# A change to a kernel

A Trainium2 kernel in Tile for eight cores. Each change is traced through the code before it is run; then its result is given, and at the end why.

## The inputs

From the reference program:

~~~python
D_MODEL = 1024
BATCH = 1
SEQ = 1024
DEPTH = 1
N_HEADS = 16
HEAD_DIM = 64
MIX_WIDTH = N_HEADS * HEAD_DIM
N_MIXERS = 2
SB_Q_BLOCK = 128
MOBA_BLOCK = 256
MOBA_TOPK = 3
MOBA_Q_CHUNK = 32
REL_BUCKETS = 32
REL_MAX_DIST = 128
LN_EPS = 1e-5
DEEPNORM_ALPHA = (2.0 * DEPTH) ** 0.25
DEEPNORM_BETA = (8.0 * DEPTH) ** -0.25
NEG_INF = -1e30
kernel_name = "hybrid_stickbreak_moba_deepnorm"
_drawn_inputs = setup_float32
def setup_float32(seed: int = 0) -> dict:
    key = jax.random.key(0)
    kx, kin, kout, kg, kb, kr = jax.random.split(key, 6)
    x = jax.random.normal(kx, (BATCH, SEQ, D_MODEL), jnp.float32)
    w_in = jax.random.normal(kin, (DEPTH, D_MODEL, 4 * MIX_WIDTH), jnp.float32) * D_MODEL ** -0.5
    w_out = (jax.random.normal(kout, (DEPTH, MIX_WIDTH, D_MODEL), jnp.float32)
             * MIX_WIDTH ** -0.5 * DEEPNORM_BETA)
    ln_g = 1.0 + 0.02 * jax.random.normal(kg, (DEPTH, D_MODEL), jnp.float32)
    ln_b = 0.02 * jax.random.normal(kb, (DEPTH, D_MODEL), jnp.float32)
    rel_table = 0.2 * jax.random.normal(kr, (REL_BUCKETS, N_HEADS), jnp.float32)
    return {"x": x, "w_in": w_in, "w_out": w_out, "ln_g": ln_g, "ln_b": ln_b,
            "rel_table": rel_table}
def setup_float32(seed=0):
    import zlib
    import numpy as np
    out = dict(_drawn_inputs(seed))
    spreads = {}
    factors = {}
    for name, (base, spread) in spreads.items():
        noise = np.random.default_rng([zlib.crc32(name.encode()), seed]).standard_normal(out[name].shape)
        drawn = base * np.exp(spread * noise) if base else spread * noise
        out[name] = __import__('jax').numpy.asarray(drawn.astype(out[name].dtype))
    for name, factor in factors.items():
        out[name] = (out[name] * factor).astype(out[name].dtype)
    return out
def setup_inputs():
    return {k: jnp.asarray(v).astype(jnp.bfloat16) for k, v in setup_float32(0).items()}
~~~

## The kernel

This version passes the check below.

~~~python
from contextlib import ExitStack
import concourse.bass as bass
import concourse.tile as tile
from concourse import mybir
from concourse.kernels.custom_comms.operand import DstId, remote_transfer
from concourse.libnrt import PhysicalAddress, logical_to_physical_core_id
from concourse.replica_groups import get_dma_mask_from_physical
F32 = mybir.dt.float32
BF = mybir.dt.bfloat16
AF = mybir.ActivationFunctionType
ALU = mybir.AluOpType
ET = mybir.EngineType
ALPHA = 2.0 ** 0.25
EPS = 1e-5 / ALPHA ** 2
ON_PE = (2, 3)
CORES = [list(range(8))]
GROUPS = [(256, 512), (0, 256), (768, 1024), (512, 768)]
def input_shard_spec():
    return {}
def kernel(tc, ins, outs):
    nc = tc.nc
    x, w_in, w_out = ins["x"], ins["w_in"], ins["w_out"]
    out = outs[0]
    PS = bass.MemoryType.PSUM
    NG = len(GROUPS)
    with ExitStack() as es:
        cp = es.enter_context(tc.tile_pool(name="const", bufs=1))
        wp = es.enter_context(tc.tile_pool(name="work", bufs=1))
        ep = es.enter_context(tc.tile_pool(name="wexp", bufs=7))
        pp = es.enter_context(tc.tile_pool(name="psum", bufs=1, space=PS))
        dp = es.enter_context(tc.tile_pool(name="dram", bufs=1, space=bass.MemoryType.DRAM))
        uid = [0]
        def bank(i, shape, dt, name):
            uid[0] += 1
            return pp.tile(shape, dt, name=f"{name}{uid[0]}", offset=2048 * i)
        es.enter_context(tc.manual_schedule(engines={ET.PE, ET.Activation, ET.Pool, ET.SP, ET.DVE}))
        ident = cp.tile([128, 128], BF, name="ident")
        negone = cp.tile([128, 128], BF, name="negone")
        negtri = cp.tile([128, 128], BF, name="negtri")
        ones1 = cp.tile([128, 128], BF, name="ones1")
        eps = cp.tile([128, 1], F32, name="eps")
        warm = cp.tile([128, 512], BF, name="warm")
        nc.vector.memset(warm[:], 0.0)
        nc.vector.memset(ones1[:], 1.0)
        nc.vector.memset(negone[:], -1.0)
        nc.vector.memset(eps[:], EPS)
        nhalf = cp.tile([128, 1], F32, name="nhalf")
        nc.vector.memset(nhalf[:], -0.5)
        nc.gpsimd.affine_select(out=ident[:], in_=ones1[:], pattern=[[1, 128]], base=0,
                                channel_multiplier=-1, compare_op=ALU.is_equal, fill=0.0)
        nc.gpsimd.affine_select(out=negtri[:], in_=negone[:], pattern=[[-1, 128]], base=0,
                                channel_multiplier=1, compare_op=ALU.is_ge, fill=0.0)
        big = cp.tile([128, 4, 128], BF, name="big")
        keep = cp.tile([128, 4, 128], BF, name="keep")
        nc.vector.memset(big[:], 1e30)
        nc.gpsimd.affine_select(out=keep[:], in_=big[:], pattern=[[0, 4], [1, 128]], base=0,
                                channel_multiplier=-1, compare_op=ALU.is_gt, fill=0.0)
        wps = bank(0, [128, 512], F32, "wps")
        for _ in range(5):
            nc.tensor.matmul(wps[:], lhsT=warm[:, :128], rhs=warm[:], start=True, stop=True)
        xs = wp.tile([128, 2, 1024], BF, name="xs")
        xo = wp.tile([96, 1024], BF, name="xo")
        w = wp.tile([128, 4, 8, 128], BF, name="w")
        wo = wp.tile([128, 8, 4, 258], BF, name="wo")
        wv = w_in[0].rearrange("(c p) (t e) -> t p c e", p=128, t=4)
        dma = nc.sync.dma_start
        for r in range(2):
            dma(out=xs[:, r, :], in_=x[0][128 * r:128 * r + 128])
        pid = nc.sync.partition_id()
        apid = nc.scalar.partition_id()
        for i, (eng, p) in enumerate(((nc.scalar, apid), (nc.scalar, apid), (nc.sync, pid))):
            eng.dma_start(out=xo[32 * i:32 * i + 32, :], in_=x[0][bass.ds(p * 32 + 256 * (i + 1), 32), :])
        def load_w(t, parts=1):
            n = 8 // parts
            for i in range(parts):
                dma(out=w[:, t, n * i:n * i + n], in_=wv[t][:, n * i:n * i + n, bass.ds(pid * 128, 128)])
        load_w(0, 2)
        load_w(1, 2)
        split = []
        for a, b in GROUPS:
            rows = (b - a) // 8
            split.append((rows, 128 // rows))
        tot = {}
        for rows, nq in sorted(set(split)):
            fold_id = cp.tile([128, rows], F32, name=f"fid{nq}")
            nc.vector.tensor_reduce(out=fold_id[:], in_=ident[:].rearrange("p (k r) -> p r k", k=nq),
                                    axis=mybir.AxisListType.X, op=ALU.add)
            tot[nq] = cp.tile([128, 128], F32, name=f"tot{nq}")
            for q in range(nq):
                nc.vector.tensor_scalar(tot[nq][:, rows * q:rows * (q + 1)], fold_id[:], 1.0 / 1024, None, ALU.mult)
        mine, ev, ob, og = [], [], [], []
        for (a, b), (rows, nq) in zip(GROUPS, split):
            mine.append(wp.tile([128, 8, rows], BF, name=f"mine{a}"))
            ev.append(wp.tile([128, 8, rows], BF, name=f"ev{a}"))
            ob.append(wp.tile([128, 1024 // nq], BF, name=f"ob{a}"))
            og.append(wp.tile([rows, 7, 1024], BF, name=f"og{a}"))
        out_sems = [(2 * g + 1, 2 * NG + 3 + g) for g in range(NG)]
        done = 3 * NG + 3
        mx = wp.tile([128, 96, 8], BF, name="mx")
        xg = [wp.tile([128, 256, 8], BF, name=f"xg{i}") for i in range(3)]
        cc = es.enter_context(tc.collective(replica_groups=CORES, sems=3 * NG + 4,
                                            shared_outs=[t[:] for t in ev + og + xg]))
        xT = [wp.tile([128, 4, 256], BF, name=f"xT{i}") for i in range(2)]
        qT = wp.tile([128, 1024], BF, name="qT")
        kT = wp.tile([128, 1024], BF, name="kT")
        gT = wp.tile([128, 1024], F32, name="gT")
        V = wp.tile([128, 8, 128], BF, name="V")
        nacc, nz = [0], [0]
        acc_at = [4]
        deferred = []
        def flush(n=1):
            for _ in range(min(n, len(deferred))):
                deferred.pop(0)()
        def acc_tile(shape, name):
            nacc[0] += 1
            return bank(acc_at[0] + nacc[0] % 2, shape, F32, name)
        def transpose_rb(r, hf):
            cols = slice(128 * r, 128 * r + 128)
            pT = bank(4 + 2 * r + hf, [128, 4, 128], BF, "pT")
            for i in range(4):
                dc = 4 * hf + i
                nc.tensor.transpose(pT[:, i, :], xs[:, r, 128 * dc:128 * dc + 128], ident[:])
            (nc.vector.tensor_copy if hf == 0 else nc.scalar.copy)(xT[hf][:, :, cols], pT[:])
        def transpose_own():
            for hf in range(2):
                pT = bank(2 + hf, [128, 4, 96], BF, "pO")
                for i in range(4):
                    dc = 4 * hf + i
                    nc.tensor.transpose(pT[:, i, :], xo[:, 128 * dc:128 * dc + 128], ident[0:96, 0:96])
                (nc.vector.tensor_copy if hf == 0 else nc.scalar.copy)(
                    mx[:, :, 4 * hf:4 * hf + 4], pT[:].rearrange("p d r -> p r d"))
            incs = []
            for i in range(3):
                incs.append(cc.remote_dma_broadcast_einops(
                    xg[i][:].rearrange("p (r j) d -> p r (j d)", r=8),
                    mx[:, 32 * i:32 * i + 32, :].rearrange("p j d -> p (j d)"),
                    remote_sem=cc.sems[2 * NG + i], repeat="R p f -> S p R f"))
            for i in range(3):
                cc.wait_inc(cc.sems[2 * NG + i], incs[i], acquire=[xg[i][:]])
        def xcols(p, dc):
            return xT[dc // 4][:, dc % 4, :] if p == 0 else xg[p - 1][:, :, dc]
        def xblock(r, dc):
            p, o = r // 2, r % 2
            return xT[dc // 4][:, dc % 4, 128 * o:128 * o + 128] if p == 0 else xg[p - 1][:, 128 * o:128 * o + 128, dc]
        def proj_T(t, dst, scale, p):
            acc = acc_tile([128, 256], "acc")
            for dc in range(8):
                nc.tensor.matmul(acc[:], lhsT=w[:, t, dc, :], rhs=xcols(p, dc), start=dc == 0, stop=dc == 7)
            nc.vector.tensor_scalar(dst[:, 256 * p:256 * p + 256], acc[:], scale, None, ALU.mult)
            flush()
        def proj_V(p):
            acc = acc_tile([128, 2, 128], "accv")
            for i in range(2):
                for dc in range(8):
                    nc.tensor.matmul(acc[:, i, :], lhsT=xblock(2 * p + i, dc), rhs=w[:, 2, dc, :],
                                     start=dc == 0, stop=dc == 7)
            nc.vector.tensor_scalar(V[:, 2 * p:2 * p + 2, :], acc[:], 0.5 / ALPHA, None, ALU.mult)
            flush()
        def proj_G(p):
            proj_T(3, gT, 1.0, p)
        def proj_QK(p):
            proj_T(0, qT, 0.125, p)
            proj_T(1, kT, 1.0, p)
        def span(c, kb):
            lo = max(128 * kb, 512 * c)
            return lo, 512 * (c + 1) - lo
        sp, fold = {}, {}
        def softplus_steps(c, slots, at=None):
            work = []
            for kbs in slots:
                zt = bank((0, 2, 6)[nz[0] % 3] if at is None else at, [128, 2, 512], F32, "zs")
                nz[0] += 1
                off = 0
                for kb in kbs:
                    lo, n = span(c, kb)
                    for h in range(2):
                        nc.tensor.matmul(zt[:, h, off:off + n], lhsT=kT[64 * h:64 * h + 64, 128 * kb:128 * kb + 128],
                                         rhs=qT[64 * h:64 * h + 64, lo:lo + n], start=off == 0, stop=True,
                                         skip_group_check=True)
                    off += n
                work.append((kbs, zt, off))
            for kbs, zt, cols in work:
                s = wp.tile([128, 2, cols], BF, name=f"sp{c}_{kbs[0]}")
                nc.scalar.activation(s[:], zt[:, :, :cols], AF.Softplus)
                folds, off = [], 0
                for kb in kbs:
                    n = span(c, kb)[1]
                    if kb >= 4 * c:
                        nc.gpsimd.affine_select(out=s[:, :, off:off + 128], in_=s[:, :, off:off + 128],
                                                pattern=[[0, 2], [1, 128]], base=0, channel_multiplier=-1,
                                                compare_op=ALU.is_gt, fill=0.0)
                    sp[c, kb] = (s, off)
                    if kb > 0:
                        folds.append((c, kb, s, off, n))
                    off += n
                if folds:
                    deferred.append(lambda folds=folds: [fold_step(*f) for f in folds])
        def fold_step(c, kb, s, off, n):
            t = wp.tile([128, n], BF, name=f"fold{c}_{kb}")
            cols = slice(off, off + n)
            nc.vector.tensor_tensor(t[0:64, :], s[0:64, 0, cols], s[64:128, 0, cols], ALU.add)
            nc.vector.tensor_tensor(t[64:128, :], s[64:128, 1, cols], s[0:64, 1, cols], ALU.add)
            if kb < 4 * c + 3:
                prev = fold[c, kb]
                pn = prev.shape[1]
                nc.vector.tensor_tensor(t[:, n - pn:], t[:, n - pn:], prev[:], ALU.add)
            fold[c, kb - 1] = t
        wsum = cp.tile([128, 8], F32, name="wsum")
        wsj = wp.tile([128, 4, 256], BF, name="wsj")
        def row_sum_act(R):
            nc.scalar.activation(wsj[:], wo[:, R, :, 0:256], AF.Copy, accum_out=wsum[:, R:R + 1])
        def row_sum_dve(R):
            nc.vector.tensor_scalar(wsj[:], wo[:, R, :, 0:256], 1.0, None, ALU.mult, ALU.add,
                                    accum_out=wsum[:, R:R + 1])
        def row_sums_pool(a, b):
            add = nc.gpsimd.tensor_tensor
            t = wp.tile([128, b - a, 256], F32, name="wst")
            add(t[:], wo[:, a:b, 0, 0:256], wo[:, a:b, 1, 0:256], ALU.add)
            add(t[:], t[:], wo[:, a:b, 2, 0:256], ALU.add)
            add(t[:], t[:], wo[:, a:b, 3, 0:256], ALU.add)
            n = 128
            while n > 1:
                add(t[:, :, 0:n], t[:, :, 0:n], t[:, :, n:2 * n], ALU.add)
                n //= 2
            add(wsum[:, a:b], t[:, :, 0], t[:, :, 1], ALU.add)
        def mean_columns():
            hl = cp.tile([128, 8, 2], BF, name="whl")
            nc.gpsimd.tensor_scalar(wsum[:], wsum[:], 1.0 / 1024, None, ALU.mult)
            nc.gpsimd.tensor_copy(hl[:, :, 0], wsum[:])
            nc.gpsimd.tensor_tensor(hl[:, :, 1], wsum[:], hl[:, :, 0], ALU.subtract)
            for q in range(4):
                nc.gpsimd.tensor_copy(wo[:, :, q, 256:258], hl[:])
        xmn = cp.tile([128, NG], F32, name="xmn")
        px = cp.tile([128, NG], F32, name="px")
        def residual_sums():
            for g in range(NG):
                nc.vector.tensor_reduce(out=px[:, g:g + 1], in_=xres[g][:, :1024 // split[g][1]], axis=mybir.AxisListType.X, op=ALU.add)
        def residual_means():
            d = dp.tile([128, NG], F32, name="pxd")
            dma(out=d[:], in_=px[:])
            pxg = cp.tile([128, 4, NG], F32, name="pxg")
            for q in range(4):
                dma(out=pxg[32 * q:32 * q + 32], in_=d[:].rearrange("(q p) g -> p q g", q=4))
            return pxg
        def residual_means2(pxg):
            nc.vector.tensor_reduce(out=xmn[:], in_=pxg[:].rearrange("p q g -> p g q"),
                                    axis=mybir.AxisListType.X, op=ALU.add)
            nc.vector.tensor_scalar(xmn[:], xmn[:], -1.0 / 1024, None, ALU.mult)
        transpose_rb(0, 0)
        transpose_rb(0, 1)
        transpose_rb(1, 0)
        transpose_own()
        transpose_rb(1, 1)
        proj_QK(0)
        nc.vector.tensor_copy(w[0:1, 2, 0, 0:1], qT[0:1, 0:1])
        load_w(2, 2)
        load_w(3, 2)
        for R in range(8):
            dma(out=wo[:, R, :, 0:256], in_=w_out[0][128 * R:128 * R + 128, :].rearrange("p (q f) -> p q f", q=4))
        xres = []
        for a, b in GROUPS:
            rows = (b - a) // 8
            nq = 128 // rows
            xr = wp.tile([128, 1024 // nq + 2], BF, name=f"xr{a}")
            nc.gpsimd.memset(xr[:, 1024 // nq:], 0.0)
            dma(out=xr[:, :1024 // nq], in_=x[0][bass.ds(pid * rows + a, rows), :].rearrange("r (q f) -> q r f", q=nq))
            xres.append(xr)
        lngb = {}
        for rows, nq in sorted(set(split)):
            f = 1024 // nq
            lg = cp.tile([128, f], BF, name=f"lg{nq}")
            lb = cp.tile([128, f], BF, name=f"lb{nq}")
            for t, src in ((lg, ins["ln_g"]), (lb, ins["ln_b"])):
                for q in range(nq):
                    dma(out=t[rows * q:rows * (q + 1), :], in_=src[0:1, f * q:f * (q + 1)].broadcast_to([rows, f]))
            lngb[nq] = (lg, lb)
        proj_QK(1)
        proj_T(0, qT, 0.125, 2)
        softplus_steps(0, [(3, 2), (1,), (0,)])
        proj_T(1, kT, 1.0, 2)
        proj_QK(3)
        proj_V(3)
        softplus_steps(1, [(7, 6), (5,), (4,)])
        row_sum_act(0)
        row_sum_act(1)
        row_sums_pool(2, 5)
        proj_V(2)
        proj_V(1)
        proj_G(3)
        softplus_steps(1, [(3,), (2,), (1,)])
        proj_G(2)
        proj_G(1)
        softplus_steps(1, [(0,)], at=0)
        gate = wp.tile([128, 1024], F32, name="gate")
        th = wp.tile([128, 1024], F32, name="th")
        def make_tanh(a, b):
            nc.scalar.activation(th[:, a:b], gT[:, a:b], AF.Tanh, scale=0.5)
        def slots(g):
            return [(g, kb) for kb in range(GROUPS[g][1] // 128 - 2, -1, -2)]
        def geometry(g, k0):
            a, b = GROUPS[g]
            res, off = [], 0
            for kb in (k0, k0 + 1):
                lo = max(128 * kb, a)
                res.append((kb, lo, b - lo, off))
                off += b - lo
            return res, off
        ne = [0]
        def logits(batch, hook=None):
            zs = []
            for g, k0 in batch:
                a, b = GROUPS[g]
                c = a // 512
                zt = bank((2, 6, 4)[ne[0] % 3], [128, 2, 512], F32, "ze")
                ne[0] += 1
                zs.append(zt)
                geo, cols = geometry(g, k0)
                for kb, lo, n, off in geo:
                    for h in range(2):
                        hp = slice(64 * h, 64 * h + 64)
                        nc.tensor.matmul(zt[:, h, off:off + n], lhsT=kT[hp, 128 * kb:128 * kb + 128],
                                         rhs=qT[hp, lo:lo + n], start=off == 0, stop=False, skip_group_check=True)
                for kb, lo, n, off in geo:
                    clo = max(lo, 128 * (kb + 1))
                    if clo < b:
                        ft = fold[c, kb]
                        co = clo - (512 * (c + 1) - ft.shape[1])
                        for h in range(2):
                            hp = slice(64 * h, 64 * h + 64)
                            nc.tensor.matmul(zt[:, h, off + clo - lo:off + n], lhsT=negone[hp, :],
                                             rhs=ft[hp, co:co + b - clo], start=False, stop=False,
                                             skip_group_check=True)
            res = []
            for (g, k0), zt in zip(batch, zs):
                a, b = GROUPS[g]
                c = a // 512
                geo, cols = geometry(g, k0)
                for kb, lo, n, off in geo:
                    st, so = sp[c, kb]
                    so += lo - span(c, kb)[0]
                    for h in range(2):
                        nc.tensor.matmul(zt[:, h, off:off + n], lhsT=negtri[:], rhs=st[:, h, so:so + n],
                                         start=False, stop=off > 0, skip_group_check=True)
                if hook is not None:
                    hook()
                wt = ep.tile([128, 2, 512], BF, name="wt", tag="wt")
                nc.scalar.activation(wt[:, :, :cols], zt[:, :, :cols], AF.Exp)
                res.append((g, k0, wt))
            return res
        oaccs = {}
        def masks(items):
            for g, k0, wt in items:
                if k0 * 128 >= GROUPS[g][0]:
                    for _, _, _, off in geometry(g, k0)[0]:
                        nc.vector.tensor_tensor(wt[:, :, off:off + 128], wt[:, :, off:off + 128], keep[:, 0:2, :],
                                                ALU.min)
        def make_gate(a, b):
            nc.vector.scalar_tensor_tensor(gate[:, a:b], th[:, a:b], 1.0, gT[:, a:b], ALU.add, ALU.mult)
        def av(items):
            for g, k0, wt in items:
                a, b = GROUPS[g]
                if g not in oaccs:
                    oaccs[g] = bank((0, 1, 0, 6)[g], [128, 256], F32, "oacc")
                oacc = oaccs[g]
                geo, _ = geometry(g, k0)
                for kb, lo, n, off in reversed(geo):
                    first = kb == b // 128 - 1
                    pieces = [(0, 128), (128, n - 128)] if kb * 128 >= a and not first else [(0, n)]
                    for po, m in pieces:
                        o = lo - a + po
                        for h in range(2):
                            nc.tensor.matmul(oacc[64 * h:64 * h + 64, o:o + m], lhsT=V[:, kb, 64 * h:64 * h + 64],
                                             rhs=wt[:, h, off + po:off + po + m], start=first, stop=kb == 0,
                                             skip_group_check=True)
                if k0 == 0:
                    send_rows(g, oacc)
        def send_rows(g, oacc):
            a, b = GROUPS[g]
            nc.vector.tensor_tensor(mine[g][:].rearrange("p s f -> p (s f)"), oacc[:, :b - a],
                                    gate[:, a:b], ALU.mult)
            inc = cc.remote_dma_broadcast_einops(ev[g][:], mine[g][:], remote_sem=cc.sems[2 * g],
                                                 rearrange="R p S f -> S p R f", local_sem=cc.sems[done])
            cc.wait_inc(cc.sems[2 * g], inc, acquire=[ev[g][:]])
        ys, hs, sqs, pms, rss = {}, {}, {}, {}, {}
        def residual(g, bk):
            first = g not in ys
            if first:
                ys[g] = bank(bk, [128, 512], F32, "y")[:, 0:258]
            nc.tensor.matmul(ys[g], lhsT=ident[:], rhs=xres[g][:], start=first, stop=False, skip_group_check=True)
        def out_proj(g, bk, steps=range(8)):
            rows, nq = split[g]
            first = g not in ys
            if first:
                ys[g] = bank(bk, [128, 512], F32, "y")[:, 0:258]
            for R in steps:
                for q in range(nq):
                    nc.tensor.matmul(ys[g][rows * q:rows * (q + 1), :], lhsT=ev[g][:, R, :],
                                     rhs=wo[:, R, q, :], start=R == 0 and first, stop=R == 7,
                                     tile_position=(0, rows * q), skip_group_check=g in ON_PE)
        def stats(g):
            a, b = GROUPS[g]
            rows, nq = split[g]
            f = 1024 // nq
            y = ys[g]
            nm = cp.tile([128, 1], F32, name=f"nm{a}")
            nj = cp.tile([128, 2], F32, name=f"nj{a}")
            nc.vector.tensor_scalar(nj[:], y[:, f:f + 2], -1.0, xmn[:, g:g + 1], ALU.mult, ALU.add, accum_out=nm[:])
            if g in ON_PE:
                h = y[:, 0:f]
            else:
                ht = wp.tile([128, f], F32, name=f"h{a}")
                h = ht[:]
                nc.vector.tensor_tensor(h, xres[g][:, 0:f], y[:, 0:f], ALU.add)
            sq = wp.tile([128, f], F32, name=f"sq{a}")
            ss = cp.tile([128, 1], F32, name=f"ss{a}")
            nc.scalar.activation(sq[:], h, AF.Square, bias=nm[:], accum_out=ss[:])
            hs[g], sqs[g] = (h, nm), ss
        def variance(g, bk):
            pms[g] = bank(bk, [128, 512], F32, "pm")[:, 0:1]
            nc.tensor.matmul(pms[g], lhsT=tot[split[g][1]][:], rhs=sqs[g][:], start=True, stop=True)
        def deviation(g):
            rss[g] = cp.tile([128, 1], F32, name=f"sd{GROUPS[g][0]}")
            nc.scalar.activation(rss[g][:], pms[g], AF.Sqrt, bias=eps[:])
        def center(g):
            h, nm = hs[g]
            c = wp.tile([128, h.shape[1]], F32, name=f"hc{GROUPS[g][0]}")
            nc.vector.scalar_tensor_tensor(c[:], h, nm[:], lngb[split[g][1]][0][:], ALU.add, ALU.mult)
            hs[g] = c
        def rstd(g):
            vv = cp.tile([128, 1], F32, name="vv")
            rss[g] = cp.tile([128, 1], F32, name="rs")
            nc.vector.tensor_scalar(vv[:], pms[g], EPS, None, ALU.add)
            nc.gpsimd.tensor_tensor(rss[g][:], vv[:], nhalf[:], ALU.pow)
        def sqrt_table():
            sj = cp.tile([128, 1], F32, name="sj")
            nc.scalar.activation(sj[:], eps[:], AF.Sqrt)
        def recip(g):
            nc.vector.reciprocal(rss[g][:], rss[g][:])
        def final_scale(g):
            lb = lngb[split[g][1]][1]
            nc.vector.scalar_tensor_tensor(ob[g][:], hs[g][:], rss[g][:], lb[:], ALU.mult, ALU.add)
        def part(mask, q, n):
            bits = [i for i in range(16) if mask >> i & 1]
            return sum(1 << i for i in bits[q::n])
        sends = []
        def rows_out(g, parts, queue=ET.SP):
            (a, b), (rows, nq) = GROUPS[g], split[g]
            f = 1024 // nq
            edges = [sum(parts[:k]) for k in range(len(parts) + 1)]
            sends.append(len(parts))
            store = (nc.scalar if queue == ET.Activation else nc.sync).dma_start
            for arm in tc.SwitchCoreId(sorted({ET.Pool, ET.SP, queue}, key=str)):
                me = arm.logical % 8
                phys = [logical_to_physical_core_id(arm.logical - me + r, arm.node_id_4) for r in range(8)]
                cores = [get_dma_mask_from_physical(p, phys[0]) for p in phys]
                dst = PhysicalAddress.from_phys(phys[0], node_id=arm.node_id_4)
                sems = [cc.sems[i] for i in out_sems[g]]
                for k, (lo, hi) in enumerate(zip(edges, edges[1:])):
                    if me:
                        cc.remote_dma_fused([
                            remote_transfer(dst_ids=[DstId(rid=dst.rid, pnc=dst.pnc)],
                                            dma_engine_mask=part(cores[me], q - lo, hi - lo),
                                            remote_sem=sems[k].sem, src=ob[g][rows * q:rows * (q + 1), :],
                                            dst=og[g][:, me - 1, f * q:f * (q + 1)])
                            for q in range(lo, hi)], local_sem=cc.sems[done])
                if g == NG - 1:
                    inc = NG * nc.gpsimd.remote_dma_broadcast_local_sem_inc
                    if me:
                        inc += sum(sends) * cores[me].bit_count()
                    cc.wait_inc(cc.sems[done], inc, acquire_for_writing=[t[:] for t in (mine + ob if me else mine)],
                                block_collective=True)
                if me == 0:
                    def own():
                        (nc.gpsimd if g > 1 else nc.sync).dma_start(out=out[0, a:a + rows, :].rearrange("r (q f) -> q r f", q=nq), in_=ob[g][:])
                    own()
                    for k, (lo, hi) in enumerate(zip(edges, edges[1:])):
                        cols = slice(f * lo, f * hi)
                        cc.wait_inc(sems[k], sum(m.bit_count() for m in cores[1:]), acquire=[og[g][:, :, cols]])
                        ov = out[0, a + rows:b, cols].rearrange("(r p) f -> p r f", p=rows)
                        store(out=ov, in_=og[g][:, :, cols])
        A, B, C, D = [slots(g) for g in range(4)]
        w0 = logits(A + B)
        acc_at[0] = 0
        row_sum_dve(5)
        row_sum_dve(6)
        proj_G(0)
        proj_V(0)
        flush(8)
        masks(w0)
        residual_sums()
        make_tanh(0, 512)
        row_sum_act(7)
        mean_columns()
        w1 = logits(C[:3])
        make_gate(0, 512)
        av(w0)
        masks(w1)
        make_tanh(512, 1024)
        w2 = logits([C[3], D[0], D[1]])
        pxg = residual_means()
        make_gate(512, 1024)
        residual_means2(pxg)
        out_proj(0, 1)
        stats(0)
        w3 = logits(D[2:])
        residual(2, 5)
        residual(3, 7)
        sqrt_table()
        out_proj(1, 4, range(4))
        variance(0, 1)
        masks(w2)
        center(0)
        rstd(0)
        av(w1)
        av(w2[:1])
        out_proj(1, 4, range(4, 8))
        stats(1)
        final_scale(0)
        rows_out(0, (4,))
        av(w2[1:])
        av(w3)
        center(1)
        out_proj(2, 5, range(4))
        variance(1, 4)
        out_proj(2, 5, range(4, 8))
        deviation(1)
        recip(1)
        stats(2)
        final_scale(1)
        rows_out(1, (2, 2))
        out_proj(3, 7, range(6))
        out_proj(3, 7, range(6, 8))
        center(2)
        variance(2, 2)
        deviation(2)
        stats(3)
        recip(2)
        final_scale(2)
        rows_out(2, (2, 2))
        variance(3, 3)
        deviation(3)
        center(3)
        recip(3)
        final_scale(3)
        rows_out(3, (2, 2), ET.Activation)
~~~

## The check

Each version is built for the chip and then run in the instruction-level simulator with its race detector on. The run must end, and the outputs must be finite and agree with the reference within bounds. A version can fail by a data race, a semaphore race, a deadlock, NaN or inf, wrong values, a read of memory that it has not written, or a refusal by the build. The simulator fills memory that was never written with NaN and refuses most reads of bytes that still belong to an earlier tile. Tile gives a tile its slot at its first write; tiles of one tag take their slots in the order in which the code first writes them, while other ready work may be reordered; a deadlock over slots is found when the kernel is built.

## Change 1, to the kernel above

~~~diff
--- before.py
+++ after.py
@@ -234,7 +234,13 @@
         px = cp.tile([128, NG], F32, name="px")
         def residual_sums():
             for g in range(NG):
-                nc.vector.tensor_reduce(out=px[:, g:g + 1], in_=xres[g][:, :1024 // split[g][1]], axis=mybir.AxisListType.X, op=ALU.add)
+                t = wp.tile([128, 128], F32, name="xst")
+                nc.gpsimd.tensor_tensor(t[:], xres[g][:, 0:128], xres[g][:, 128:256], ALU.add)
+                n = 64
+                while n > 1:
+                    nc.gpsimd.tensor_tensor(t[:, 0:n], t[:, 0:n], t[:, n:2 * n], ALU.add)
+                    n //= 2
+                nc.gpsimd.tensor_tensor(px[:, g:g + 1], t[:, 0:1], t[:, 1:2], ALU.add)
         def residual_means():
             d = dp.tile([128, NG], F32, name="pxd")
             dma(out=d[:], in_=px[:])
@@ -483,11 +489,12 @@
         acc_at[0] = 0
         row_sum_dve(5)
         row_sum_dve(6)
+        residual_sums()
+        pxg = residual_means()
         proj_G(0)
         proj_V(0)
         flush(8)
         masks(w0)
-        residual_sums()
         make_tanh(0, 512)
         row_sum_act(7)
         mean_columns()
@@ -497,20 +504,21 @@
         masks(w1)
         make_tanh(512, 1024)
         w2 = logits([C[3], D[0], D[1]])
-        pxg = residual_means()
         make_gate(512, 1024)
         residual_means2(pxg)
         out_proj(0, 1)
         stats(0)
         w3 = logits(D[2:])
+        sqrt_table()
         residual(2, 5)
         residual(3, 7)
-        sqrt_table()
+        variance(0, 1)
         out_proj(1, 4, range(4))
-        variance(0, 1)
         masks(w2)
         center(0)
         rstd(0)
+        final_scale(0)
+        rows_out(0, (4,))
         av(w1)
         av(w2[:1])
         out_proj(1, 4, range(4, 8))
~~~

### Trace

1. The diff by hunk.
 - Hunk 1: `residual_sums` moves from a DVE `tensor_reduce` to GpSimd adds through a new tile `xst` [128,128] F32 in `wp` (bufs=1), writing `px[:, g:g+1]`.
 - Hunk 2: `residual_sums()` and `pxg = residual_means()` move up, after `row_sum_dve(6)`.
 - Hunk 3: the later `residual_means()` goes; `sqrt_table()` precedes `residual`; `variance(0, 1)` (bank 1) precedes `out_proj(1, 4, range(4))`; `final_scale(0)` and `rows_out(0, (4,))` are added after `rstd(0)`, touching `ob[0]`, `og[0]`, `cc.sems[1]` and `cc.sems[done]`.

2. Do the halving adds give the full sum? Every group has 256 rows, so rows=32, nq=4 and f=256. `xres[g][:, 0:128]` plus `[128:256]` covers 256 columns. Trips: n=64 adds t[64:128] into t[0:64]; n=8 adds t[8:16]; n=2 adds t[2:4] into t[0:2]; n becomes 1 and the loop ends. The last add is t[0]+t[1]. The sum is complete.

3. Are the operands legal for Pool? All are SBUF. Each partition stays on its own core, so the cross-core staleness the Trainium skill describes for consecutive Pool instructions has no place here. In-place adds read a disjoint upper half and the same lower elements. `xst` is 512 bytes per partition, used by Pool alone for all four g.

4. Is `px` written before its new DMA? Program order is four `px` writes, then `dma(out=d[:], in_=px[:])`. The `xres` loads were issued before `proj_QK(1)`. SP waits for Pool, Pool for earlier SP loads: no cycle. `residual_means2(pxg)` still follows the four `pxg` loads and precedes `stats(0)`, which reads `xmn`.

5. Does the earlier `variance(0, 1)` overwrite live data in bank 1? `stats(0)` reads `ys[0]` into `nj` and `ht`, since 0 is not in `ON_PE`, and `h` is then SBUF. The matmul needs `ss`, produced after both reads. `out_proj(1, 4, ...)` uses bank 4. `sqrt_table` keeps its place among ACT instructions, since `residual` is PE work. These moves close.

6. Is the early `final_scale(0)` supplied? `center(0)` sets `hs[0]`, and `rstd(0)` sets `rss[0]`, both just before. The first `rows_out(0, (4,))` is supplied.

7. Were the old calls removed? Hunk 3 has 20 old lines and 21 new ones, ending at `out_proj(1, 4, range(4, 8))`. The following lines of the base, `stats(1)`, `final_scale(0)`, `rows_out(0, (4,))`, lie outside it and remain. So group 0 is scaled and sent twice.

8. What does the second `final_scale(0)` meet? On cores 1 to 7 the first `remote_dma_fused` reads `src=ob[g][rows * q:rows * (q + 1), :]`, completing on `cc.sems[done]`. The only wait for `done` is under `if g == NG - 1`, with `acquire_for_writing` covering `mine + ob`. That comes with group 3. The second DVE write of `ob[0]` thus has no printed wait for the send's read. The Trainium skill's DMA page says the completion semaphore is the ordering available; issue alone is not completion. Equal bytes do not remove the unordered access.

9. What happens at core 0? Both calls use `out_sems[0][0]` = 1. The first wait expects the sum of bit counts of seven senders. Core 1's second send can add its increments before core 2's first has landed, so different increments can meet that wait. The second send also rewrites `og[0]` while the first `store` may read it; no reply from core 0 orders them.

10. Do the totals hang? `sends` becomes 1,1,1,2,2 in call order up to group 2, then 2 is appended for group 3: before, 1+2+2+2=7; now 1+1+2+2+2=8. (The list is 1,1,2,2,2, correcting the one just given.) Each call part contributes its core's whole mask once across parts by the same formula, so the extra send is counted in `inc`. The second sems[1] increment also arrives, so no missing increment appears.

11. Weighing: the arithmetic and early moves hold. The duplicated call leaves a DVE write over a source of an open remote send, then a doubly fed semaphore and rewritten `og[0]`. The `ob[0]` overwrite comes before the second send on each sender, so a data race is forecast first, with the semaphore race on `cc.sems[1]` close behind.

Verdict before the run: it fails with a data race (chance of passing: 4 in 100).

### Result

The version failed with a data race.

~~~text
concourse.bass_interp.WorkerRaceCondition: Worker process crashed during simulation: 2 (exit code 1), 3 (exit code 1), 4 (exit code 1), 5 (exit code 1), 6 (exit code 1), 7 (exit code 1), 8 (exit code 1)
Worker 2 raised bass_rust.RaceCondition: Single-core race (core 1)
WRITE(ob256_160) without proper synchronization with prior op READ(ob256_160) that updates collective_15_88 to 48, but this WRITE only waited on collective_15_88 >= 0. The prior op reads the source of core 1's remote-DMA group 6 and is complete once direction 0 of the group's 4 has arrived (directions are numbered from 0, transfer by transfer: first the read_sems of a transfer's sources on other cores, then the write_sems of its destinations; a group in which some transfer has neither has one more direction, which never arrives): it has not arrived. The prior op is SDMA packets on hostgen queu [cut]
Prior Instruction I-891 :  PL RemoteDMAHostgenTriggerAnt wait:S[monotonic_255]>=R[Pool_monotonic_255_cnt] out=[dt.bfloat16@og256_161_set:[[7168, 32], [1, 256]], dt.bfloat16@og256_161_set+256:[[7168, 32], [1, 256]], dt.bfloat16@og256_161_set+512:[[7168, 32], [1, 256]], dt.bfloat16@og256_161_set+768:[[7168, 32], [1, 256]]] in=[dt.bfloat16@ob256_160_set:[[256, 32], [1, 256]], dt.bfloat16@ob256_160_set+8192:[[256, 32], [1, 256]], dt.bfloat16@ob256_160_set+16384:[[256, 32], [1, 256]], dt.bfloat16@ob256_160_set+24576:[[256, 32], [1, 256]]] local_sem_update=SyncUpdate(sync_type='semaphore', id=116, a [cut]
Current Instruction I-1570 : DVE TensorScalarPtr wait:S[DVE_88]>=80 out=[dt.bfloat16@ob256_160_set:[[256, 128], [1, 256]]] in=[dt.float32@hc256_876_set:[[256, 128], [1, 256]], dt.float32@rs_879_set:[[1, 128], [1, 1]], dt.bfloat16@lb4_279_set:[[256, 128], [1, 256]]] op0=AluOpType.mult reverse0=False op1=AluOpType.add reverse1=False apply_transpose=False is_tensor_scalar_addr=False is_scalar_tensor_tensor=True is_tensor_tensor_scan=False negate_second_output=False  update:S[DVE_88]++1 layer=timed_kernel
~~~

## Trying a fix

Steps 7 and 8 found this fault: I-1570 is the second `final_scale(0)`, writing ob256_160 on core 1, and I-891 is the first `rows_out(0, (4,))` still reading it, with collective_15_88 waited on only at 0. The earlier pair is the change's aim, so the later pair must go.

~~~diff
--- before.py
+++ after.py
@@ -524,6 +524,4 @@
         out_proj(1, 4, range(4, 8))
         stats(1)
-        final_scale(0)
-        rows_out(0, (4,))
         av(w2[1:])
         av(w3)
~~~

With one scale and one send for group 0, `ob[0]` and `og[0]` are written once, `cc.sems[1]` gains one set of counts, and `sends` returns to 1, 2, 2, 2. The remaining risk is the new Pool order: the send of group 0 now precedes the broadcast of group 2, whose inputs do not depend on it, and it needs only `final_scale(0)`. The receiving waits sit on SP, so no cycle appears, and passing is likely. Chance of passing: 91 in 100.

The patched version passed the check.

The pass confirms that the leftover pair was the fault; the patched version was not run on a chip. The patch cures it and gives up no intended move. Deleting the early pair instead would also leave one send, but would undo that hoist. "The receiving waits sit on SP" holds for group 0, not for all: group 3 stores through `ET.Activation`, and each `ev[g]` is awaited by its matmuls.

## Why change 1 failed

The reported read, one of this send's four, counts as complete once the send's completion count or direction 0 of its group has arrived, as the message says. By default `cc.wait_inc` executes nothing itself: this core's later writes of the tiles it names wait for the count. The one for `cc.sems[done]` that names `ob` is declared with group 3, after the second write of `ob[0]`, so it cannot hold that write. In the passing kernel the scale and send ran once per group, so no later write of `ob` existed. On a chip this pair would likely do no harm: `hs[0]`, `rss[0]` and `lb` are unchanged, so the second write puts identical bytes; not run.

The trace in hindsight. Steps 7 and 8 decided it, and the seven crashed workers fit step 8's cores 1 to 7.

Step 10 is false in "whole mask once across parts": each part uses the whole mask, so a `(2, 2)` call contributes it twice, as `sends.append(len(parts))` counts. Its first list had a 1 too many and was corrected in place; the sum of 8 is right.

Step 9's second fault, the twice-fed `cc.sems[1]` and rewritten `og[0]`, was not reported; the patched version lacks it, having one `rows_out` call per group. That version's pass supports steps 2 to 6 in the simulator only.

To carry over. When a change moves a scale-and-send call earlier, check that the old call is gone; a second write of a remote send's source needs a wait before it that shows that send's read of it complete, for instance by its completion count.
